# A change to a kernel

A Trainium2 kernel in Tile for eight cores. Each change is traced through the code before it is run; then its result is given, and at the end why.

## The inputs

From the reference program:

~~~python
D_MODEL = 2048
BATCH = 1
SEQ = 256
DEPTH = 1
MEM_LEN = 256
CHUNK = 64
EPS = 1e-6
GLA_HEADS = 4
GLA_DK = D_MODEL // 16
GLA_DV = D_MODEL // 8
GLA_QK = GLA_HEADS * GLA_DK
GLA_V = GLA_HEADS * GLA_DV
GLA_RANK = 16
GLA_TAU = 16.0
GDN_HEADS = 8
GDN_DK = D_MODEL // 16
GDN_DV = D_MODEL // 16
GDN_QK = GDN_HEADS * GDN_DK
GDN_V = GDN_HEADS * GDN_DV
CONV_W = 4
XA_HEADS = 4
XA_DH = D_MODEL // 8
XA_W = XA_HEADS * XA_DH
N_BRANCH = 3
D_FF = ((8 * D_MODEL // 3 + 255) // 256) * 256
IN_SIZES = (GLA_QK, GLA_QK, GLA_V, GLA_RANK, GLA_V,
            2 * GDN_QK + GDN_V, GDN_HEADS, GDN_HEADS, GDN_V,
            XA_W, N_BRANCH * D_MODEL)
W_IN_COLS = sum(IN_SIZES)
kernel_name = "hybrid_gla_gdn_memxattn_macaron"
~~~

## The kernel

This version passes the check below.

~~~python
import ml_dtypes
import numpy as np
import concourse.bass as bass
from concourse import mybir
BF = mybir.dt.bfloat16
F32 = mybir.dt.float32
OP = mybir.AluOpType
AF = mybir.ActivationFunctionType
AX = mybir.AxisListType
GROUPS = [list(range(8))]
D = 2048
EPS = 1e-6
FF = 5632
FC = 704
SQ = 128 ** -0.5
BIG = float(2.0 ** 52)
DEPTH = 4
ALL = ("core_a", "core_b", "hbm")
def input_shard_spec():
    return {
        "w_ffn1_down": (None, ALL, None),
        "w_ffn2_down": (None, ALL, None),
        "w_out": (None, ALL, None),
        "w_mem_kv": (None, None, ALL),
        "w_up_gla": (None, None, ALL),
        "w_up_gdn": (None, None, ALL),
        "w_up_xa": (None, None, ALL),
    }
def _constants():
    i = np.arange(128)
    j, f = i[:, None], i[None, :]
    eye = (j == f)
    upper = (j <= f)
    same16 = (j // 16) == (f // 16)
    def off_upper(b):
        return ((j // (2 * b)) == (f // (2 * b))) & ((j // b) % 2 == 0) & ((f // b) % 2 == 1)
    mats = [
        eye,
        upper,
        np.ones((128, 128)),
        -1.0 * (same16 & (j > f)),
        -1.0 * (same16 & (j < f)),
        off_upper(16),
        off_upper(32),
        off_upper(64),
    ]
    return np.concatenate([np.asarray(m, np.float32) for m in mats], axis=1).astype(ml_dtypes.bfloat16)
def kernel(tc, ins, outs):
    nc = tc.nc
    out = outs[0]
    PE, DVE, ACT, POOL, SP = nc.tensor, nc.vector, nc.scalar, nc.gpsimd, nc.sync
    def tt(o, a, b, op, eng=None):
        return (eng or DVE).tensor_tensor(out=o, in0=a, in1=b, op=op)
    def ts(o, a, s1, s2, op0, op1=None, eng=None):
        if op1 is None:
            return (eng or DVE).tensor_scalar(out=o, in0=a, scalar1=s1, scalar2=None, op0=op0)
        return (eng or DVE).tensor_scalar(out=o, in0=a, scalar1=s1, scalar2=s2, op0=op0, op1=op1)
    def stt(o, a, s, b, op0, op1):
        return DVE.scalar_tensor_tensor(out=o, in0=a, scalar=s, in1=b, op0=op0, op1=op1)
    tab = {"load": None, "acts": []}
    def order(after, before):
        tc.add_manual_dep(
            after.ins, before.ins.name,
            mybir.DependencyInfo(mybir.DependencyClass.NoSync, mybir.DependencyReason.SCHED_ONLY),
            reason="table")
    def table(name):
        ld = ACT.preload_act_table_set(name)
        for a in tab["acts"]:
            order(ld, a)
        tab["load"], tab["acts"] = ld, []
    def act(o, a, f, **kw):
        r = ACT.activation(out=o, in_=a, func=f, **kw)
        if f in (AF.Exp, AF.Ln, AF.Silu):
            order(r, tab["load"])
            tab["acts"].append(r)
        return r
    def mm(o, l, r, start=True, stop=True):
        return PE.matmul(o, lhsT=l, rhs=r, start=start, stop=stop)
    def rsqrt(o, a, scale=1.0, tmp=None):
        t = o if tmp is None else tmp
        act(t, a, AF.Ln, scale=scale, bias=epsc[:])
        act(o, t, AF.Exp, scale=-0.5)
    def sigmoid(o, a, shape):
        n = int(np.prod(shape[1:]))
        t = T("sgt", [128, 384], F32)[0:shape[0], 0:n]
        if len(shape) == 3:
            t = t.rearrange("p (a b) -> p a b", a=shape[1])
        ts(t, a, -40.0, None, OP.max)
        act(t, t, AF.Exp, scale=-1.0)
        act(t, t, AF.Ln, bias=1.0)
        act(o, t, AF.Exp, scale=-1.0)
    pools = [
        tc.sbuf_pool(name="sb", bufs=1),
        tc.psum_pool(name="acc", bufs=4),
        tc.psum_pool(name="sm", bufs=4),
    ]
    sb = pools[0].__enter__()
    accp = pools[1].__enter__()
    smp = pools[2].__enter__()
    def T(name, shape, dt=BF, tag=None, **kw):
        return sb.tile(shape, dt, name=name, tag=tag or name, **kw)
    def acc(shape, dt=F32):
        return accp.tile(shape, dt, name="acc", tag="acc")
    def small(shape, dt=F32):
        return smp.tile(shape, dt, name="sm", tag="sm")
    epsc = T("epsc", [128, 1], F32)
    DVE.memset(epsc[:], EPS)
    cp = POOL.partition_id()
    ps_ = SP.partition_id()
    pv = DVE.partition_id()
    wd = []
    def wdma(o, i):
        d = SP.dma_start(out=o, in_=i)
        if len(wd) >= DEPTH:
            tc.add_manual_dep(
                d.ins, wd[-DEPTH].ins.name,
                mybir.DependencyInfo(mybir.DependencyClass.Sync, mybir.DependencyReason.DATA),
                reason="pace")
        wd.append(d)
        return d
    table("natural_log_exp_and_others")
    xt = [T("xt%d" % t, [128, D]) for t in range(2)]
    for t in range(2):
        wdma(xt[t][:], ins["x"][0, t * 128:(t + 1) * 128, :])
    cst = T("cst", [128, 8, 128])
    cdram = nc.inline_tensor(_constants(), name="cmats")
    POOL.dma_start(out=cst[:].rearrange("p a b -> p (a b)"), in_=cdram[:, :])
    vrow = T("vrow", [112, 128])
    for n, k in enumerate(("n_ffn1_pre", "n_ffn1_post", "n_mix_pre", "mem_norm", "n_mix_post", "n_ffn2_pre", "n_ffn2_post")):
        POOL.dma_start(out=vrow[n * 16:(n + 1) * 16, :], in_=ins[k][0, :].rearrange("(r c) -> r c", c=128))
    hg, eh = cp // 2, cp % 2
    v2 = T("v2", [16, 128])
    DVE.memset(v2[:], 0.0)
    for s in range(3):
        POOL.dma_start(out=v2[4 * s:4 * s + 4, :], in_=ins["gdn_conv"][0, :, bass.ds(cp * 128 + s * 1024, 128)])
    POOL.dma_start(out=v2[12:13, :], in_=ins["gla_b_lr"][0:1, bass.ds(hg * 128, 128)])
    POOL.dma_start(out=v2[13:14, :], in_=ins["gla_norm"][0:1, bass.ds(eh * 128, 128)])
    POOL.dma_start(out=v2[14:15, :], in_=ins["gdn_norm"][0:1, :])
    wlr2 = T("wlr2", [16, 128])
    POOL.dma_start(out=wlr2[:], in_=ins["gla_w_lr2"][0, :, bass.ds(hg * 128, 128)])
    gsc = T("gsc", [128, 2])
    POOL.dma_start(out=gsc[:, 0:1], in_=ins["gdn_a_log"][0, bass.ds(cp, 1)].partition_broadcast(128))
    POOL.dma_start(out=gsc[:, 1:2], in_=ins["gdn_dt_bias"][0, bass.ds(cp, 1)].partition_broadcast(128))
    xo = T("xo", [32, D], tag="wup1")
    for h in range(2):
        POOL.dma_start(out=xo[16 * h:16 * h + 16, :], in_=ins["x"][0, bass.ds(cp * 16 + h * 128, 16), :])
    def load_gu(w, name):
        wgu = [T("%s%d" % (name, g), [128, 4, 2, FC], tag="g%d" % g) for g in range(4)]
        for kt in range(16):
            wdma(wgu[kt // 4][:, kt % 4], w[0, kt * 128:(kt + 1) * 128, :].rearrange("p (g c) -> p g c", g=2)[:, :, bass.ds(ps_ * FC, FC)])
        return wgu
    wgu = load_gu(ins["w_ffn1_gu"], "wgu")
    wdn = T("wdn", [128, 6, D], tag="N")
    for k in range(5):
        wdma(wdn[:, k, :], ins["w_ffn1_down"][0, k * 128:(k + 1) * 128, :])
    wdma(wdn[0:64, 5, :], ins["w_ffn1_down"][0, 640:704, :])
    memt = [None, None]
    eye, upper, ones = cst[:, 0, :], cst[:, 1, :], cst[:, 2, :]
    nb16l = cst[:, 3, :]
    mstack = cst[:, 4:8, :]
    f32c = T("f32c", [128, 3, 128], F32)
    DVE.tensor_copy(f32c[:], cst[:, 0:3, :])
    eyef, upperf, onesf = f32c[:, 0, :], f32c[:, 1, :], f32c[:, 2, :]
    onD = T("onD", [128, 3, 128])
    DVE.memset(onD[:, 0, :], 1.0 / D)
    DVE.memset(onD[:, 1, :], 1.0 / 256)
    DVE.memset(onD[:, 2, :], 1.0 / 128)
    pt = small([128, 128], BF)
    PE.transpose(pt[:, 0:112], vrow[:], eye[0:112, 0:112])
    vcol = T("vcol", [128, 112], F32)
    DVE.tensor_copy(vcol[:], pt[:, 0:112])
    pre1, post1, premix, gmem, postmix, pre2, post2 = (vcol[:, 16 * n:16 * n + 16] for n in range(7))
    xw = T("xw", [128, 16, 256], tag="A8")
    def transposed(dst, src, gains):
        for g in range(4):
            p = small([128, 4, 256], BF)
            for d in range(4):
                k = 4 * g + d
                for t in range(2):
                    PE.transpose(p[:, d, t * 128:(t + 1) * 128], src[t][:, k * 128:(k + 1) * 128], eye)
            for d in range(4):
                k = 4 * g + d
                if d % 2 == 0:
                    ts(dst[:, k, :], p[:, d, :], gains[:, k:k + 1], None, OP.mult)
                else:
                    act(dst[:, k, :], p[:, d, :], AF.Copy, scale=gains[:, k:k + 1])
    transposed(xw, xt, pre1)
    def row_stats(src, name):
        col = T(name + "c", [128, 2], F32)
        row = T(name + "r", [128, 256], F32, tag="rowst")
        for t in range(2):
            junk = T("junk", [128, D], BF, tag="wup0")
            act(junk[:], src[t][:], AF.Square, accum_out=col[:, t:t + 1])
        rsqrt(col[:], col[:], scale=1.0 / D)
        p = small([128, 256])
        for t in range(2):
            cb = T("cb", [128, 128], F32, tag="yw", bufs=2)
            ts(cb[:], onesf, col[:, t:t + 1], None, OP.mult)
            mm(p[:, t * 128:(t + 1) * 128], cb[:], eyef)
        DVE.tensor_copy(row[:], p[:])
        return col, row
    _, rB = row_stats(xt, "rx")
    table("silu_and_others")
    ts(post1, post1, 0.5, None, OP.mult)
    ts(post2, post2, 0.5, None, OP.mult)
    p2 = small([128, 128], BF)
    PE.transpose(p2[:, 0:16], v2[:], eye[0:16, 0:16])
    v2c = T("v2c", [128, 16], F32)
    DVE.tensor_copy(v2c[:], p2[:, 0:16])
    blr, glan, gdnn = v2c[:, 12:13], v2c[:, 13:14], v2c[:, 14:15]
    ts(v2c[:, 13:15], v2c[:, 13:15], SQ, None, OP.mult)
    dg = T("dg", [128, 12, 128])
    for n in range(12):
        ts(dg[:, n, :], eye, v2c[:, n:n + 1], None, OP.mult)
    dtc = T("dtc", [128, 1], F32)
    DVE.tensor_copy(dtc[:], gsc[:, 1:2])
    xoT = T("xoT", [128, 16, 32])
    p3 = small([128, 16, 32], BF)
    for k in range(16):
        PE.transpose(p3[:, k, :], xo[:, k * 128:(k + 1) * 128], eye[0:32, 0:32])
    DVE.tensor_copy(xoT[:], p3[:])
    def wg(kt, m, g):
        return wgu[kt // 4][:, kt % 4, g, m * 128:(m + 1) * 128]
    def pack_tail(name):
        wtl = T(name, [128, 16, 2, 64], tag="w_r")
        for g in range(4):
            DVE.tensor_copy(wtl[:, 4 * g:4 * g + 4], wgu[g][:, :, :, 640:704])
        return lambda kt: wtl[:, kt].rearrange("p g c -> p (g c)")
    actT = T("actT", [128, 6, 256])
    def ffn1_gu():
        pairs = [acc([128, 2, 256]) for _ in range(4)] + [small([128, 2, 256])]
        tail = small([128, 256])
        def step(m, kt):
            if m < 5:
                for g in range(2):
                    mm(pairs[m][:, g, :], wg(kt, m, g), xw[:, kt, :],
                       start=kt == 0 and g == 0, stop=kt == 15 and g == 1)
            else:
                mm(tail[:], wtail(kt), xw[:, kt, :], start=kt == 0, stop=kt == 15)
        wtail = pack_tail("wtl")
        for kt in range(12):
            for m in range(5):
                step(m, kt)
        for m in range(6):
            for kt in range(12 if m < 5 else 0, 16):
                step(m, kt)
        for m in range(6):
            gs = T("gs", [128, 256], F32, tag="yw", bufs=2)
            us = T("us", [128, 256], BF, tag="sq", bufs=2)
            if m < 5:
                tt(gs[:], pairs[m][:, 0, :], rB[:], OP.mult)
                act(gs[:], gs[:], AF.Silu)
                tt(us[:], pairs[m][:, 1, :], rB[:], OP.mult)
                tt(actT[:, m, :], gs[:], us[:], OP.mult)
            else:
                tt(gs[:], tail[:], rB[:], OP.mult)
                act(gs[0:64], gs[0:64], AF.Silu)
                tt(actT[0:64, 5, :], gs[0:64], gs[64:128], OP.mult)
    def down(h, wk):
        ps = [acc([128, 4, 128]) for _ in range(4)]
        def step(k, d):
            r = 64 if k == 5 else 128
            mm(ps[d // 4][:, d % 4, :], wk(k)[0:r, d * 128:(d + 1) * 128], actT[0:r, k, h * 128:(h + 1) * 128],
               start=k == 0 and d % 4 == 0, stop=k == 4 and d % 4 == 3)
        for k in (0, 1, 2, 3, 5):
            for d in range(16):
                step(k, d)
        for d in range(16):
            step(4, d)
        return ps
    snd = [T("snd%d" % h, [128, 8, 256]) for h in range(2)]
    rcv = [T("rcv%d" % h, [128, 8, 256]) for h in range(2)]
    def exchange(dst, src, mode, pat, h):
        with tc.collective(replica_groups=GROUPS, shared_outs=[dst], sems=1, stream="s%d" % h) as cc:
            (r,) = cc.sems
            inc = cc.remote_dma_broadcast_einops(dst, src, remote_sem=r, **{mode: pat})
            cc.wait_inc(r, inc, acquire=[dst])
    def scatter(h, ps):
        for b in range(4):
            o = snd[h][:].rearrange("p r (d t) -> p d r t", d=16)[:, 4 * b:4 * b + 4]
            i = ps[b][:].rearrange("p d (r t) -> p d r t", r=8)
            if b % 2 == 0:
                DVE.tensor_copy(o, i)
            else:
                ACT.copy(o, i)
        exchange(rcv[h][:], snd[h][:], "rearrange", "R p S f -> S p R f", h)
    usnd = [T("usnd%d" % h, [128, 256]) for h in range(2)]
    uu = [[T("u%d_%d" % (s, h), [128, 8, 256], tag="u%d" % h) for h in range(2)] for s in range(2)]
    def b16(col):
        return col.unsqueeze(2).broadcast_to([128, 16, 16])
    def rtok(r):
        return r.unsqueeze(1).broadcast_to([128, 16, 16])
    def rms_row(sq, n, mat):
        p = small([128, 16])
        for d in range(16):
            mm(p[:], mat, sq[:, d * 16:(d + 1) * 16], start=d == 0, stop=d == 15)
        r = T("rr", [128, 16], F32, bufs=4)
        rsqrt(r[:], p[:])
        return r
    def post(h, wpost, res, hnew):
        y = small([128, 256])
        for r in range(8):
            mm(y[:], eye, rcv[h][:, r, :], start=r == 0, stop=r == 7)
        sq = T("sq", [128, 256], BF, bufs=2)
        act(sq[:], y[:], AF.Square)
        yw = T("yw", [128, 16, 16], F32, bufs=2)
        tt(yw[:], y[:].rearrange("p (d t) -> p d t", d=16), b16(wpost), OP.mult)
        r = rms_row(sq, 16, onD[:, 0, :])
        tt(yw[:], yw[:], rtok(r[:]), OP.mult)
        tt(hnew, yw[:], res, OP.add)
    def prenorm(h, hcur, wpre, dst):
        sq = T("sq2", [128, 16, 16], BF, tag="sq", bufs=2)
        act(sq[:], hcur, AF.Square)
        hw = T("hw", [128, 16, 16], F32, tag="yw", bufs=2)
        tt(hw[:], hcur, b16(wpre), OP.mult)
        r = rms_row(sq[:].rearrange("p d t -> p (d t)"), 16, onD[:, 0, :])
        tt(usnd[h][:].rearrange("p (d t) -> p d t", d=16), hw[:], rtok(r[:]), OP.mult)
        exchange(dst[:], usnd[h][:], "repeat", "R p f -> S p R f", h)
    h1 = [T("h1_%d" % h, [128, 16, 16], F32) for h in range(2)]
    h2 = [T("h2_%d" % h, [128, 16, 16], F32) for h in range(2)]
    ffn1_gu()
    table("natural_log_exp_and_others")
    for h in range(2):
        ps = down(h, lambda k: wdn[:, k, :])
        scatter(h, ps)
    for h in range(2):
        post(h, post1, xoT[:, :, 16 * h:16 * h + 16], h1[h][:])
        prenorm(h, h1[h][:], premix, uu[0][h])
    wmem = T("wmem", [128, 16, 256], tag="M")
    memt = [T("memt%d" % t, [128, D], tag="xt%d" % t) for t in range(2)]
    for t in range(2):
        wdma(memt[t][:], ins["mem"][0, t * 128:(t + 1) * 128, :])
    wdma(wmem[:], ins["w_mem_kv"][0].rearrange("(k p) c -> p k c", p=128))
    memw = T("memw", [128, 16, 256], tag="A8")
    transposed(memw, memt, gmem)
    _, rM = row_stats(memt, "rm")
    kv = T("kv", [128, 2, 256])
    for b in range(2):
        p = acc([128, 256])
        for kt in range(16):
            mm(p[:], wmem[:, kt, b * 128:(b + 1) * 128], memw[:, kt, :], start=kt == 0, stop=kt == 15)
        tt(kv[:, b, :], p[:], rM[:], OP.mult)
    kvall = T("kvall", [128, 8, 512], tag="A8")
    exchange(kvall[:], kv[:].rearrange("p b m -> p (b m)"), "repeat", "R p f -> S p R f", 0)
    mkT = T("mkT", [128, 2, 256])
    mvT = T("mvT", [128, 2, 256])
    DVE.tensor_copy(mkT[:].rearrange("p b m -> p (b m)"), kvall[:, bass.ds(pv // 2, 1), :].rearrange("p a f -> p (a f)"))
    DVE.tensor_copy(mvT[:].rearrange("p b m -> p (b m)"), kvall[:, bass.ds(pv // 2 + 4, 1), :].rearrange("p a f -> p (a f)"))
    mv = T("mv", [128, 2, 256])
    p = small([128, 2, 256], BF)
    for b in range(2):
        for m in range(2):
            PE.transpose(p[:, m, b * 128:(b + 1) * 128], mvT[:, b, m * 128:(m + 1) * 128], eye)
    DVE.tensor_copy(mv[:], p[:])
    win = ins["w_in"][0].rearrange("(k p) c -> p k c", p=128)
    def wcols(t, j, off, n):
        wdma(t[:, j, :, :], win[:, :, bass.ds(off, n)])
        return t[:, j]
    hs = ps_ // 2
    pr = [T("wpr%d" % g, [128, 2, 16, 128], tag="g%d" % g) for g in range(3)]
    w_dk = wcols(pr[0], 0, ps_ * 128 + 4112, 128)
    wsm = T("wsm", [128, 16, 32])
    wdma(wsm[:, :, 0:16], win[:, :, 2048:2064])
    wdma(wsm[:, :, 16:32], win[:, :, 6160:6176])
    w_dq = wcols(pr[0], 1, ps_ * 128 + 3088, 128)
    w_dv = wcols(pr[1], 0, ps_ * 128 + 5136, 128)
    w_lk = wcols(pr[1], 1, hs * 128 + 512, 128)
    w_lq = wcols(pr[2], 0, hs * 128, 128)
    w_lv = wcols(T("w_lv", [128, 1, 16, 256], tag="g3"), 0, hs * 256 + 1024, 256)
    w_xq = wcols(T("w_xq", [128, 1, 16, 256]), 0, hs * 256 + 7200, 256)
    w_z = wcols(pr[2], 1, ps_ * 128 + 6176, 128)
    w_r = wcols(T("w_r", [128, 1, 16, 128]), 0, ps_ * 128 + 2064, 128)
    wgate = T("wgate", [128, 16, 3, 256], tag="N")
    for b in range(3):
        wdma(wgate[:, :, b, :], win[:, :, bass.ds(ps_ * 256 + 8224 + 2048 * b, 256)])
    ea = T("ea", [128, 1], F32)
    act(ea[:], gsc[:, 0:1], AF.Exp)
    xr = T("xr", [128, 3, 3 + 256])
    DVE.memset(xr[:, :, 0:3], 0.0)
    Sg = T("Sg", [128, 256])
    Sd = T("Sd", [128, 128])
    opay = [T("opay%d" % h, [128, 384]) for h in range(2)]
    oall = [T("oall%d" % h, [128, 8, 384], tag="xt%d" % h) for h in range(2)]
    def W(name, shape, dt=F32, bufs=1, tag=None):
        return T(name, shape, dt, bufs=bufs, tag=tag)
    def bh(ap, n):
        return ap.unsqueeze(1).broadcast_to([128, n, ap.shape[1]])
    class Half:
        pass
    def proj(h):
        s = Half()
        u = uu[0][h]
        def ut(kt):
            return u[:].rearrange("p r (d t) -> p r d t", d=16)[:, :, kt, :]
        def feat(w, o, c0=0):
            for kt in range(16):
                mm(o, w[:, kt, c0:c0 + 128], ut(kt), start=kt == 0, stop=kt == 15)
        s.ut, s.feat = ut, feat
        for n, w in ((1, w_dk), (0, w_dq), (2, w_dv)):
            p = acc([128, 128])
            feat(w, p[:])
            ACT.copy(xr[:, n, 3 + h * 128:3 + (h + 1) * 128], p[:])
            if n == 1:
                p = acc([32, 128])
                for kt in range(16):
                    mm(p[:], wsm[:, kt, :], ut(kt), start=kt == 0, stop=kt == 15)
                s.smf = W("smf", [32, 128], F32)
                ACT.copy(s.smf[:], p[:])
                s.lrT = W("lrT", [16, 128], BF, bufs=2)
                DVE.tensor_copy(s.lrT[:], p[0:16, :])
                p = small([128, 32])
                PE.transpose(p[:], s.smf[:], eyef[0:32, 0:32])
                s.smt = W("smt", [128, 32], F32, bufs=2)
                DVE.tensor_copy(s.smt[:], p[:])
        p = acc([128, 2, 128])
        feat(w_lq, p[:, 0, :])
        feat(w_lk, p[:, 1, :])
        s.lqk = W("lqk", [128, 2, 128], BF, bufs=2)
        ACT.copy(s.lqk[:], p[:])
        p = acc([128, 2, 128])
        for b in range(2):
            feat(w_lv, p[:, b, :], 128 * b)
        lvT = W("lvT", [128, 2, 128], BF)
        ACT.copy(lvT[:], p[:])
        p = small([128, 256], BF)
        for b in range(2):
            PE.transpose(p[:, b * 128:(b + 1) * 128], lvT[:, b, :], eye)
        s.lv = W("lv", [128, 256], BF, bufs=2)
        ACT.copy(s.lv[:], p[:])
        us = W("usel", [128, 4, 256], BF)
        DVE.tensor_copy(us[:].rearrange("p r f -> p (r f)"),
                        u[:, bass.ds((pv % 2) * 4, 4), :].rearrange("p r f -> p (r f)"))
        p = acc([128, 2, 64])
        for b in range(2):
            for kt in range(16):
                mm(p[:, b, :], w_xq[:, kt, b * 128:(b + 1) * 128],
                   us[:].rearrange("p r (d t) -> p r d t", d=16)[:, :, kt, :], start=kt == 0, stop=kt == 15)
        s.xq = W("xq", [128, 2, 64], BF, bufs=2)
        ACT.copy(s.xq[:], p[:])
        return s
    def gated(h, s):
        p = acc([128, 2, 128])
        s.feat(w_z, p[:, 0, :])
        s.feat(w_r, p[:, 1, :])
        e = W("zre", [128, 2, 128], BF)
        sigmoid(e[:], p[:], [128, 2, 128])
        s.zz = W("zz", [128, 2, 128], BF, bufs=2)
        stt(s.zz[:, 0, :], p[:, 0, :], gdnn, e[:, 0, :], OP.mult, OP.mult)
        stt(s.zz[:, 1, :], p[:, 1, :], glan, e[:, 1, :], OP.mult, OP.mult)
    def gdn(h, s):
        cps = small([128, 3, 128])
        for n in (1, 0, 2):
            for w in range(4):
                x = xr[:, n, h * 128 + w:h * 128 + w + 128]
                m = dg[:, 4 * n + w, :]
                if n == 2:
                    mm(cps[:, 2, :], x, m, start=w == 0, stop=w == 3)
                else:
                    mm(cps[:, n, :], m, x, start=w == 0, stop=w == 3)
        e = W("ce", [128, 3, 128], BF)
        sigmoid(e[:], cps[:], [128, 3, 128])
        sil = W("sil", [128, 3, 128], BF)
        tt(sil[:], cps[:], e[:], OP.mult)
        sq = W("csq", [128, 2, 128], BF)
        act(sq[:], sil[:, 0:2, :], AF.Square)
        p = small([128, 2, 128])
        mm(p[:], ones, sq[:])
        rs = W("crs", [128, 2, 128], BF)
        rsqrt(rs[:], p[:], tmp=W("rtmp", [128, 256], tag="sgt")[:].rearrange("p (a b) -> p a b", a=2))
        qk = W("qk", [128, 2, 128], BF)
        tt(qk[:], sil[:, 0:2, :], rs[:], OP.mult)
        qT, kT = qk[:, 0, :], qk[:, 1, :]
        ba = W("ba", [128, 2])
        DVE.tensor_copy(ba[:].unsqueeze(2), s.smt[:, 16:32].rearrange("p (b a) -> p b a", b=2)[:, :, bass.ds(pv, 1)])
        bet = W("bet", [128, 1])
        sigmoid(bet[:], ba[:, 0:1], [128, 1])
        l = W("gl1", [128, 1])
        act(l[:], ba[:, 1:2], AF.Abs, bias=dtc[:])
        act(l[:], l[:], AF.Exp, scale=-1.0)
        act(l[:], l[:], AF.Ln, bias=1.0)
        mx = W("gmx", [128, 1])
        ts(mx[:], ba[:, 1:2], dtc[:], 0.0, OP.add, OP.max)
        gn = W("gn", [128, 1])
        stt(gn[:], l[:], mx[:], ea[:], OP.add, OP.mult)
        gb = W("gb", [128, 2, 128])
        act(gb[:, 0, :], onesf, AF.Copy, scale=gn[:])
        act(gb[:, 1, :], onesf, AF.Copy, scale=bet[:])
        pg = small([128, 3, 128])
        mm(pg[:, 0, :], gb[:, 0, :], upperf)
        mm(pg[:, 1, :], gb[:, 1, :], eyef)
        mm(pg[:, 2, 0:1], upperf, gn[:])
        G = W("Gcol", [128, 2])
        DVE.tensor_copy(G[:, 0:1], pg[:, 2, 0:1])
        ts(G[:, 1:2], pg[:, 0, 127:128], -1.0, None, OP.mult)
        X = W("X", [128, 2, 128], BF)
        ts(X[:, 0, :], pg[:, 0, :], G[:, 0:1], 0.0, OP.subtract, OP.max)
        ts(X[:, 1, :], pg[:, 0, :], G[:, 0:1], 0.0, OP.subtract, OP.min)
        act(X[:, 0, :], X[:, 0, :], AF.Exp, scale=-1.0)
        act(X[:, 1, :], X[:, 1, :], AF.Exp)
        tt(X[:, 0, :], X[:, 0, :], upper, OP.mult)
        tt(X[:, 1, :], X[:, 1, :], nb16l, OP.mult)
        pk = small([128, 2, 128])
        mm(pk[:], kT, qk[:])
        at = W("at", [128, 128], BF)
        tt(at[:], pk[:, 0, :], X[:, 0, :], OP.mult)
        ar = W("ar", [128, 128], BF)
        tt(ar[:], pk[:, 1, :], X[:, 0, :], OP.mult)
        tt(ar[:], ar[:], pg[:, 1, :], OP.mult)
        L = W("L", [128, 5, 128], BF)
        stt(L[:, 0, :], pk[:, 1, :], bet[:], X[:, 1, :], OP.mult, OP.mult)
        tt(L[:, 1:5, :], bh(ar[:], 4), mstack, OP.mult)
        TT = W("TT0", [128, 2, 128], BF, bufs=4, tag="TT")
        tt(TT[:], L[:, 0:2, :], bh(eye, 2), OP.add)
        def update(TT, P, n):
            pu = small([128, 2, 128])
            mm(pu[:, 0, :], TT[:, 1, :], P[:, 0, :])
            mm(pu[:, 1, :], P[:, 0, :], TT[:, 1, :])
            T2 = W("TT%d" % n, [128, 2, 128], BF, bufs=4, tag="TT")
            tt(T2[:], TT[:], pu[:], OP.add)
            return T2
        cur = L[:, 0:2, :]
        for n in range(3):
            w = 2 if n < 2 else 1
            pp = small([128, 2, 128])
            mm(pp[:, 0, :], cur[:, 1, :], cur[:, 0, :])
            if n < 2:
                mm(pp[:, 1, :], cur[:, 0, :], cur[:, 1, :])
            P = W("P%d" % n, [128, 2, 128], BF, bufs=2, tag="PP")
            ACT.copy(P[:, 0:w, :], pp[:, 0:w, :])
            TT = update(TT, P, n + 1)
            cur = P
        for n in range(3):
            px = small([128, 128])
            mm(px[:], L[:, 2 + n, :], TT[:, 0, :])
            Xm = W("Xm%d" % n, [128, 128], BF, bufs=2, tag="Xm")
            ACT.copy(Xm[:], px[:])
            pu = small([128, 2, 128])
            if n < 2:
                mm(pu[:, 0, :], TT[:, 1, :], Xm[:])
            mm(pu[:, 1, :], Xm[:], TT[:, 1, :])
            T2 = W("TM%d" % n, [128, 2, 128], BF, bufs=4, tag="TT")
            lo = 0 if n < 2 else 1
            tt(T2[:, lo:2, :], TT[:, lo:2, :], pu[:, lo:2, :], OP.subtract)
            TT = T2
        R = W("R", [128, 128], BF)
        if h == 0:
            act(R[:], sil[:, 2, :], AF.Copy, scale=bet[:])
        else:
            ng = W("ng", [128, 1])
            act(ng[:], G[:, 0:1], AF.Exp, scale=-1.0)
            ts(ng[:], ng[:], -1.0, None, OP.mult)
            pks = small([128, 128])
            mm(pks[:], kT, Sd[:])
            rv = W("rv", [128, 128], BF)
            stt(rv[:], pks[:], ng[:], sil[:, 2, :], OP.mult, OP.add)
            act(R[:], rv[:], AF.Copy, scale=bet[:])
        pvn = small([128, 128])
        mm(pvn[:], TT[:, 1, :], R[:])
        Vn = W("Vn", [128, 128], BF)
        ACT.copy(Vn[:], pvn[:])
        po = small([128, 128])
        mm(po[:], Vn[:], at[:], start=True, stop=h == 0)
        if h == 1:
            eg = W("eg", [128, 128], BF)
            act(eg[:], pg[:, 0, :], AF.Exp, scale=-1.0)
            qe = W("qe", [128, 128], BF)
            tt(qe[:], qT, eg[:], OP.mult)
            mm(po[:], Sd[:], qe[:], start=False, stop=True)
        else:
            dc = W("dc", [128, 1])
            act(dc[:], G[:, 0:1], AF.Exp, bias=G[:, 1:2])
            Vd = W("Vd", [128, 128], BF)
            act(Vd[:], pvn[:], AF.Copy, scale=dc[:])
            pkt = small([128, 128], BF)
            PE.transpose(pkt[:], kT, eye)
            kt_ = W("ktok", [128, 128], BF)
            DVE.tensor_copy(kt_[:], pkt[:])
            pS = small([128, 128])
            mm(pS[:], kt_[:], Vd[:])
            ACT.copy(Sd[:], pS[:])
        osq = W("osq", [128, 128], BF)
        act(osq[:], po[:], AF.Square, scale=SQ)
        pr = small([128, 128])
        mm(pr[:], onD[:, 2, :], osq[:])
        rr = W("orr", [128, 128], BF)
        rsqrt(rr[:], pr[:], tmp=W("rtmp", [128, 256], tag="sgt")[:, 0:128])
        tt(rr[:], rr[:], po[:], OP.mult)
        tt(opay[h][:, 128:256], rr[:], s.zz[:, 0, :], OP.mult)
    def gla(h, s):
        pg = small([128, 128])
        mm(pg[:], wlr2[:], s.lrT[:])
        l = W("ll", [128, 128])
        act(l[:], pg[:], AF.Abs, bias=blr)
        act(l[:], l[:], AF.Exp, scale=-1.0)
        act(l[:], l[:], AF.Ln, bias=1.0)
        mn = W("lmn", [128, 128])
        ts(mn[:], pg[:], blr, 0.0, OP.add, OP.min)
        tt(l[:], l[:], mn[:], OP.subtract)
        P = W("lP", [128, 128])
        DVE.tensor_tensor_scan(out=P[:], data0=onesf, data1=l[:], initial=0.0, op0=OP.mult, op1=OP.add)
        md = W("lmd", [128, 5])
        ts(md[:, 0:4], P[:, 15:128:32], 1.0 / 16, None, OP.mult)
        ts(md[:, 4:5], P[:, 127:128], -1.0 / 16, None, OP.mult)
        nmd = W("lnmd", [128, 4])
        ts(nmd[:], P[:, 15:128:32], -1.0 / 16, None, OP.mult)
        eq = W("leq", [128, 128], BF)
        ek = W("lek", [128, 4, 128], BF)
        for a in range(4):
            act(eq[:, 32 * a:32 * a + 32], P[:, 32 * a:32 * a + 32], AF.Exp, scale=-1.0 / 16, bias=md[:, a:a + 1])
            act(ek[:, a, :], P[:], AF.Exp, scale=1.0 / 16, bias=nmd[:, a:a + 1])
        q, k = s.lqk[:, 0, :], s.lqk[:, 1, :]
        qd = W("lqd", [128, 128], BF)
        stt(qd[:], eq[:], BIG, q, OP.min, OP.mult)
        kd = W("lkd", [128, 4, 128], BF)
        stt(kd[:], ek[:], BIG, bh(k, 4), OP.min, OP.mult)
        pa = small([128, 128])
        for a in range(4):
            mm(pa[:, 32 * a:32 * a + 32], kd[:, a, :], qd[:, 32 * a:32 * a + 32])
        at = W("lat", [128, 128], BF)
        tt(at[:], pa[:], upper, OP.mult)
        po = small([128, 2, 128])
        if h == 1:
            eqi = W("leqi", [128, 128], BF)
            act(eqi[:], P[:], AF.Exp, scale=-1.0 / 16)
            qi = W("lqi", [128, 128], BF)
            tt(qi[:], eqi[:], q, OP.mult)
        for b in range(2):
            mm(po[:, b, :], s.lv[:, b * 128:(b + 1) * 128], at[:], start=True, stop=h == 0)
            if h == 1:
                mm(po[:, b, :], Sg[:, b * 128:(b + 1) * 128], qi[:], start=False, stop=True)
        if h == 0:
            ekl = W("lekl", [128, 128], BF)
            act(ekl[:], P[:], AF.Exp, scale=1.0 / 16, bias=md[:, 4:5])
            kl = W("lkl", [128, 128], BF)
            tt(kl[:], ekl[:], k, OP.mult)
            pk = small([128, 128], BF)
            PE.transpose(pk[:], kl[:], eye)
            klt = W("lklt", [128, 128], BF)
            DVE.tensor_copy(klt[:], pk[:])
            pS = small([128, 256])
            mm(pS[:], klt[:], s.lv[:])
            ACT.copy(Sg[:], pS[:])
        osq = W("losq", [128, 2, 128], BF)
        act(osq[:], po[:], AF.Square, scale=SQ)
        pr = small([128, 128])
        for b in range(2):
            mm(pr[:], onD[:, 1, :], osq[:, b, :], start=b == 0, stop=b == 1)
        rr = W("lrr", [128, 128], BF)
        rsqrt(rr[:], pr[:], tmp=W("rtmp", [128, 256], tag="sgt")[:, 0:128])
        os_ = W("los", [128, 2, 128], BF)
        ACT.copy(os_[:], po[:])
        tt(rr[:], rr[:], os_[:].rearrange("p b t -> p (b t)")[:, bass.ds((pv % 2) * 128, 128)], OP.mult)
        tt(opay[h][:, 0:128], rr[:], s.zz[:, 1, :], OP.mult)
    def xa(h, s):
        pS = small([64, 256])
        for b in range(2):
            mm(pS[:], s.xq[:, b, :], mkT[:, b, :], start=b == 0, stop=b == 1)
        mx = W("xmx", [64, 2])
        DVE.tensor_reduce(out=mx[:, 0:1], in_=pS[:], axis=AX.X, op=OP.max)
        ts(mx[:, 0:1], mx[:, 0:1], -1.0 / 16, None, OP.mult)
        P = W("xP", [64, 256], BF)
        act(P[:], pS[:], AF.Exp, scale=1.0 / 16, bias=mx[:, 0:1], accum_out=mx[:, 1:2])
        ri = W("xri", [64, 1])
        DVE.reciprocal(out=ri[:], in_=mx[:, 1:2])
        Pb = W("xPb", [64, 256], BF)
        act(Pb[:], P[:], AF.Copy, scale=ri[:])
        pt = small([128, 2, 64], BF)
        for m in range(2):
            PE.transpose(pt[:, m, :], Pb[:, m * 128:(m + 1) * 128], eye[0:64, 0:64])
        PT = W("xPT", [128, 2, 64], BF)
        DVE.tensor_copy(PT[:], pt[:])
        po = small([128, 2, 64])
        for b in range(2):
            for m in range(2):
                mm(po[:, b, :], mv[:, m, b * 128:(b + 1) * 128], PT[:, m, :], start=m == 0, stop=m == 1)
        ACT.copy(opay[h][:, 256:384].rearrange("p (b t) -> p b t", b=2), po[:])
    def gates(h, s):
        s.sg = []
        for b in range(3):
            p = acc([128, 2, 128])
            for d in range(2):
                for kt in range(16):
                    mm(p[:, d, :], wgate[:, kt, b, d * 128:(d + 1) * 128], s.ut(kt), start=kt == 0, stop=kt == 15)
            g = W("sg%d" % b, [128, 2, 128], BF, bufs=2)
            sigmoid(g[:], p[:], [128, 2, 128])
            s.sg.append(g)
    hv = []
    for h in range(2):
        s = proj(h)
        hv.append(s)
        gated(h, s)
        xa(h, s)
        gla(h, s)
        gdn(h, s)
        exchange(oall[h][:], opay[h][:], "repeat", "R p f -> S p R f", h)
    for h in range(2):
        gates(h, hv[h])
    wup = []
    for b, (k, tag) in enumerate((("w_up_gla", "wup0"), ("w_up_gdn", "wup1"), ("w_up_xa", "wup2"))):
        t = T("wup%d" % b, [128, 8, 256], tag=tag)
        wdma(t[:], ins[k][0].rearrange("(k p) c -> p k c", p=128))
        wup.append(t)
    wout = T("wout", [128, 2, D], tag="M")
    wdma(wout[:], ins["w_out"][0].rearrange("(k p) c -> p k c", p=128))
    wgu = load_gu(ins["w_ffn2_gu"], "wgv")
    wdn2 = T("wdn2", [128, 6, D], tag="N")
    for k in range(5):
        wdma(wdn2[:, k, :], ins["w_ffn2_down"][0, k * 128:(k + 1) * 128, :])
    wdma(wdn2[0:64, 5, :], ins["w_ffn2_down"][0, 640:704, :])
    def mix(h, s):
        mixT = W("mixT", [128, 2, 128], BF)
        m = []
        for b in (0, 2, 1):
            p = acc([128, 2, 128])
            for d in range(2):
                for k in range(8):
                    if b < 2:
                        r = oall[h][:, k, 128 * b:128 * b + 128]
                    else:
                        r = oall[h][:, 2 * (k // 2):2 * (k // 2) + 2, 256 + 64 * (k % 2):320 + 64 * (k % 2)]
                    mm(p[:, d, :], wup[b][:, k, d * 128:(d + 1) * 128], r, start=k == 0, stop=k == 7)
            t = W("mx%d" % b, [128, 2, 128], BF, tag=("ce", "sil", "lek")[b])
            tt(t[:], p[:], s.sg[b][:], OP.mult)
            m.append(t)
        tt(m[0][:], m[0][:], m[1][:], OP.add)
        tt(mixT[:], m[0][:], m[2][:], OP.add)
        ps = [acc([128, 4, 128]) for _ in range(4)]
        for d in range(16):
            for k in range(2):
                mm(ps[d // 4][:, d % 4, :], wout[:, k, d * 128:(d + 1) * 128], mixT[:, k, :], start=k == 0, stop=k == 1)
        scatter(h, ps)
    for h in range(2):
        mix(h, hv[h])
    for h in range(2):
        post(h, postmix, h1[h][:], h2[h][:])
        prenorm(h, h2[h][:], pre2, uu[1][h])
    wtail = pack_tail("wtl2")
    def ffn2_gu(h):
        u = uu[1][h]
        def ut(kt):
            return u[:].rearrange("p r (d t) -> p r d t", d=16)[:, :, kt, :]
        c = slice(h * 128, (h + 1) * 128)
        for m in range(6):
            p = acc([128, 2, 128])
            gs = T("gs", [128, 256], F32, tag="yw", bufs=2)
            if m < 5:
                for g in range(2):
                    for kt in range(16):
                        mm(p[:, g, :], wg(kt, m, g), ut(kt), start=kt == 0, stop=kt == 15)
                sigmoid(gs[:, 0:128], p[:, 0, :], [128, 128])
                tt(gs[:, 0:128], gs[:, 0:128], p[:, 0, :], OP.mult)
                tt(actT[:, m, c], gs[:, 0:128], p[:, 1, :], OP.mult)
            else:
                for kt in range(16):
                    mm(p[:, 0, :], wtail(kt), ut(kt), start=kt == 0, stop=kt == 15)
                sigmoid(gs[0:64, 0:128], p[0:64, 0, :], [64, 128])
                tt(gs[0:64, 0:128], gs[0:64, 0:128], p[0:64, 0, :], OP.mult)
                tt(actT[0:64, 5, c], gs[0:64, 0:128], p[64:128, 0, :], OP.mult)
    for h in range(2):
        ffn2_gu(h)
    fin = [T("fin%d" % h, [128, 8, 256], tag="u%d" % h) for h in range(2)]
    for h in range(2):
        ps = down(h, lambda k: wdn2[:, k, :])
        scatter(h, ps)
    for h in range(2):
        ho = T("ho", [128, 16, 16], BF, tag="usnd%d" % h)
        post(h, post2, h2[h][:], ho[:])
        p = small([128, 2, 128], BF)
        for g in range(2):
            PE.transpose(p[:, g, :], ho[:, 8 * g:8 * g + 8, :].rearrange("p d t -> p (d t)"), eye)
        fs = T("fs", [128, 256], BF, tag="sq", bufs=2)
        DVE.tensor_copy(fs[:], p[:].rearrange("p g d -> p (g d)"))
        exchange(fin[h][:], fs[:], "repeat", "R p f -> S p R f", h)
        o = out[0, h * 128:(h + 1) * 128, :].rearrange("(r t) (g b i) -> g b t r i", r=8, g=2, b=8)
        i = fin[h][:].rearrange("p r (g i) -> g p r i", g=2)
        for g in range(2):
            for b in range(8):
                (SP if b % 2 == 0 else ACT).dma_start(out=o[g, b], in_=i[g, 16 * b:16 * b + 16])
    for p in reversed(pools):
        p.__exit__(None, None, None)
~~~

## The check

Each version is built for the chip and then run in the instruction-level simulator with its race detector on. The run must end, and the outputs must be finite and agree with the reference within bounds. A version can fail by a data race, a semaphore race, a deadlock, NaN or inf, wrong values, a read of memory that it has not written, or a refusal by the build. The simulator fills memory that was never written with NaN and refuses most reads of bytes that still belong to an earlier tile. Tile gives a tile its slot at its first write; tiles of one tag take their slots in the order in which the code first writes them, while other ready work may be reordered; a deadlock over slots is found when the kernel is built. The race detector takes semaphore waits and drains, with what follows from them, as order. Queue order serves between TensorE's matmuls and transposes, except in the row-tile case below; on another engine it does not order a compute instruction's write after an earlier compute instruction's read, whatever the distance. It also counts as data races, when nothing orders them, two engines on one PSUM bank and 32-partition quadrant, reads included; two matmuls from different row tiles of one tiling mode into one bank and quadrant; and two Pool instructions in which different Q7 cores both read or both write the same 16 partitions, the cores being counted from each operand's start partition. A wait on an engine's compute instruction covers its earlier compute instructions. Most reads of SBUF or PSUM bytes last written under another tensor's name are refused, padding included.

## Change 1, to the kernel above

~~~diff
--- before.py
+++ after.py
@@ -14,7 +14,7 @@
 FC = 704
 SQ = 128 ** -0.5
 BIG = float(2.0 ** 52)
-DEPTH = 4
+DEPTH = 3
 ALL = ("core_a", "core_b", "hbm")
 def input_shard_spec():
     return {
@@ -80,9 +80,9 @@
         t = o if tmp is None else tmp
         act(t, a, AF.Ln, scale=scale, bias=epsc[:])
         act(o, t, AF.Exp, scale=-0.5)
-    def sigmoid(o, a, shape):
+    def sigmoid(o, a, shape, tmp=None):
         n = int(np.prod(shape[1:]))
-        t = T("sgt", [128, 384], F32)[0:shape[0], 0:n]
+        t = (tmp or T)("sgt", [128, 384], F32)[0:shape[0], 0:n]
         if len(shape) == 3:
             t = t.rearrange("p (a b) -> p a b", a=shape[1])
         ts(t, a, -40.0, None, OP.max)
@@ -120,14 +120,16 @@
         return d
     table("natural_log_exp_and_others")
     xt = [T("xt%d" % t, [128, D]) for t in range(2)]
-    for t in range(2):
-        wdma(xt[t][:], ins["x"][0, t * 128:(t + 1) * 128, :])
+    def load_x(c):
+        for t in range(2):
+            wdma(xt[t][:, c * 512:(c + 1) * 512], ins["x"][0, t * 128:(t + 1) * 128, c * 512:(c + 1) * 512])
     cst = T("cst", [128, 8, 128])
     cdram = nc.inline_tensor(_constants(), name="cmats")
-    POOL.dma_start(out=cst[:].rearrange("p a b -> p (a b)"), in_=cdram[:, :])
+    ACT.dma_start(out=cst[:, 0, :], in_=cdram[:, 0:128])
     vrow = T("vrow", [112, 128])
     for n, k in enumerate(("n_ffn1_pre", "n_ffn1_post", "n_mix_pre", "mem_norm", "n_mix_post", "n_ffn2_pre", "n_ffn2_post")):
-        POOL.dma_start(out=vrow[n * 16:(n + 1) * 16, :], in_=ins[k][0, :].rearrange("(r c) -> r c", c=128))
+        ACT.dma_start(out=vrow[n * 16:(n + 1) * 16, :], in_=ins[k][0, :].rearrange("(r c) -> r c", c=128))
+    ACT.dma_start(out=cst[:, 1:8, :].rearrange("p a b -> p (a b)"), in_=cdram[:, 128:1024])
     hg, eh = cp // 2, cp % 2
     v2 = T("v2", [16, 128])
     DVE.memset(v2[:], 0.0)
@@ -144,12 +146,14 @@
     xo = T("xo", [32, D], tag="wup1")
     for h in range(2):
         POOL.dma_start(out=xo[16 * h:16 * h + 16, :], in_=ins["x"][0, bass.ds(cp * 16 + h * 128, 16), :])
-    def load_gu(w, name):
+    def load_gu(w, name, before=None):
         wgu = [T("%s%d" % (name, g), [128, 4, 2, FC], tag="g%d" % g) for g in range(4)]
         for kt in range(16):
+            if before is not None and kt % 2 == 0 and kt < 8:
+                before(kt // 2)
             wdma(wgu[kt // 4][:, kt % 4], w[0, kt * 128:(kt + 1) * 128, :].rearrange("p (g c) -> p g c", g=2)[:, :, bass.ds(ps_ * FC, FC)])
         return wgu
-    wgu = load_gu(ins["w_ffn1_gu"], "wgu")
+    wgu = load_gu(ins["w_ffn1_gu"], "wgu", load_x)
     wdn = T("wdn", [128, 6, D], tag="N")
     for k in range(5):
         wdma(wdn[:, k, :], ins["w_ffn1_down"][0, k * 128:(k + 1) * 128, :])
@@ -330,7 +334,8 @@
     memt = [T("memt%d" % t, [128, D], tag="xt%d" % t) for t in range(2)]
     for t in range(2):
         wdma(memt[t][:], ins["mem"][0, t * 128:(t + 1) * 128, :])
-    wdma(wmem[:], ins["w_mem_kv"][0].rearrange("(k p) c -> p k c", p=128))
+    for k in range(0, 16, 8):
+        wdma(wmem[:, k:k + 8, :], ins["w_mem_kv"][0].rearrange("(k p) c -> p k c", p=128)[:, k:k + 8, :])
     memw = T("memw", [128, 16, 256], tag="A8")
     transposed(memw, memt, gmem)
     _, rM = row_stats(memt, "rm")
@@ -354,7 +359,8 @@
     DVE.tensor_copy(mv[:], p[:])
     win = ins["w_in"][0].rearrange("(k p) c -> p k c", p=128)
     def wcols(t, j, off, n):
-        wdma(t[:, j, :, :], win[:, :, bass.ds(off, n)])
+        for k in range(0, 16, 8):
+            wdma(t[:, j, k:k + 8, :], win[:, k:k + 8, bass.ds(off, n)])
         return t[:, j]
     hs = ps_ // 2
     pr = [T("wpr%d" % g, [128, 2, 16, 128], tag="g%d" % g) for g in range(3)]
@@ -372,7 +378,8 @@
     w_r = wcols(T("w_r", [128, 1, 16, 128]), 0, ps_ * 128 + 2064, 128)
     wgate = T("wgate", [128, 16, 3, 256], tag="N")
     for b in range(3):
-        wdma(wgate[:, :, b, :], win[:, :, bass.ds(ps_ * 256 + 8224 + 2048 * b, 256)])
+        for k in range(0, 16, 8):
+            wdma(wgate[:, k:k + 8, b, :], win[:, k:k + 8, bass.ds(ps_ * 256 + 8224 + 2048 * b, 256)])
     ea = T("ea", [128, 1], F32)
     act(ea[:], gsc[:, 0:1], AF.Exp)
     xr = T("xr", [128, 3, 3 + 256])
@@ -381,8 +388,33 @@
     Sd = T("Sd", [128, 128])
     opay = [T("opay%d" % h, [128, 384]) for h in range(2)]
     oall = [T("oall%d" % h, [128, 8, 384], tag="xt%d" % h) for h in range(2)]
+    scr = [T("scr%d" % n, [128, w], BF, tag=t) for n, (t, w) in enumerate((("A8", 4096), ("snd1", 2048), ("rcv1", 2048)))]
+    free = [[t, 0] for t in scr]
+    rings, where = {}, {"half": 0}
+    class View:
+        def __init__(self, ap):
+            self.ap = ap
+        def __getitem__(self, k):
+            return self.ap if k == slice(None) else self.ap[k]
+    def carve(shape, dt):
+        n = int(np.prod(shape[1:]))
+        words = n * (2 if dt is F32 else 1)
+        f = next(f for f in free if f[1] + words <= f[0].shape[1])
+        ap = f[0][0:shape[0], f[1]:f[1] + words]
+        f[1] += words
+        if dt is F32:
+            ap = ap.bitcast(F32)
+        if len(shape) == 3:
+            ap = ap.rearrange("p (a b) -> p a b", a=shape[1])
+        return View(ap)
     def W(name, shape, dt=F32, bufs=1, tag=None):
-        return T(name, shape, dt, bufs=bufs, tag=tag)
+        if where["half"] == 0:
+            return T(name, shape, dt, bufs=bufs, tag=tag)
+        ring = rings.setdefault(tag or name, [0, []])
+        if len(ring[1]) < bufs:
+            ring[1].append(carve(shape, dt))
+        ring[0] += 1
+        return ring[1][(ring[0] - 1) % bufs]
     def bh(ap, n):
         return ap.unsqueeze(1).broadcast_to([128, n, ap.shape[1]])
     class Half:
@@ -458,7 +490,7 @@
                 else:
                     mm(cps[:, n, :], m, x, start=w == 0, stop=w == 3)
         e = W("ce", [128, 3, 128], BF)
-        sigmoid(e[:], cps[:], [128, 3, 128])
+        sigmoid(e[:], cps[:], [128, 3, 128], W)
         sil = W("sil", [128, 3, 128], BF)
         tt(sil[:], cps[:], e[:], OP.mult)
         sq = W("csq", [128, 2, 128], BF)
@@ -466,14 +498,14 @@
         p = small([128, 2, 128])
         mm(p[:], ones, sq[:])
         rs = W("crs", [128, 2, 128], BF)
-        rsqrt(rs[:], p[:], tmp=W("rtmp", [128, 256], tag="sgt")[:].rearrange("p (a b) -> p a b", a=2))
+        rsqrt(rs[:], p[:], tmp=W("rtmp", [128, 384], tag="sgt")[:, 0:256].rearrange("p (a b) -> p a b", a=2))
         qk = W("qk", [128, 2, 128], BF)
         tt(qk[:], sil[:, 0:2, :], rs[:], OP.mult)
         qT, kT = qk[:, 0, :], qk[:, 1, :]
         ba = W("ba", [128, 2])
         DVE.tensor_copy(ba[:].unsqueeze(2), s.smt[:, 16:32].rearrange("p (b a) -> p b a", b=2)[:, :, bass.ds(pv, 1)])
         bet = W("bet", [128, 1])
-        sigmoid(bet[:], ba[:, 0:1], [128, 1])
+        sigmoid(bet[:], ba[:, 0:1], [128, 1], W)
         l = W("gl1", [128, 1])
         act(l[:], ba[:, 1:2], AF.Abs, bias=dtc[:])
         act(l[:], l[:], AF.Exp, scale=-1.0)
@@ -499,13 +531,17 @@
         act(X[:, 1, :], X[:, 1, :], AF.Exp)
         tt(X[:, 0, :], X[:, 0, :], upper, OP.mult)
         tt(X[:, 1, :], X[:, 1, :], nb16l, OP.mult)
+        Xb = W("Xb", [128, 128], BF)
+        tt(Xb[:], X[:, 0, :], pg[:, 1, :], OP.mult)
+        if h == 1:
+            eg = W("eg", [128, 128], BF)
+            act(eg[:], pg[:, 0, :], AF.Exp, scale=-1.0)
         pk = small([128, 2, 128])
         mm(pk[:], kT, qk[:])
         at = W("at", [128, 128], BF)
         tt(at[:], pk[:, 0, :], X[:, 0, :], OP.mult)
         ar = W("ar", [128, 128], BF)
-        tt(ar[:], pk[:, 1, :], X[:, 0, :], OP.mult)
-        tt(ar[:], ar[:], pg[:, 1, :], OP.mult)
+        tt(ar[:], pk[:, 1, :], Xb[:], OP.mult)
         L = W("L", [128, 5, 128], BF)
         stt(L[:, 0, :], pk[:, 1, :], bet[:], X[:, 1, :], OP.mult, OP.mult)
         tt(L[:, 1:5, :], bh(ar[:], 4), mstack, OP.mult)
@@ -561,8 +597,6 @@
         po = small([128, 128])
         mm(po[:], Vn[:], at[:], start=True, stop=h == 0)
         if h == 1:
-            eg = W("eg", [128, 128], BF)
-            act(eg[:], pg[:, 0, :], AF.Exp, scale=-1.0)
             qe = W("qe", [128, 128], BF)
             tt(qe[:], qT, eg[:], OP.mult)
             mm(po[:], Sd[:], qe[:], start=False, stop=True)
@@ -583,7 +617,7 @@
         pr = small([128, 128])
         mm(pr[:], onD[:, 2, :], osq[:])
         rr = W("orr", [128, 128], BF)
-        rsqrt(rr[:], pr[:], tmp=W("rtmp", [128, 256], tag="sgt")[:, 0:128])
+        rsqrt(rr[:], pr[:], tmp=W("rtmp", [128, 384], tag="sgt")[:, 0:128])
         tt(rr[:], rr[:], po[:], OP.mult)
         tt(opay[h][:, 128:256], rr[:], s.zz[:, 0, :], OP.mult)
     def gla(h, s):
@@ -646,7 +680,7 @@
         for b in range(2):
             mm(pr[:], onD[:, 1, :], osq[:, b, :], start=b == 0, stop=b == 1)
         rr = W("lrr", [128, 128], BF)
-        rsqrt(rr[:], pr[:], tmp=W("rtmp", [128, 256], tag="sgt")[:, 0:128])
+        rsqrt(rr[:], pr[:], tmp=W("rtmp", [128, 384], tag="sgt")[:, 0:128])
         os_ = W("los", [128, 2, 128], BF)
         ACT.copy(os_[:], po[:])
         tt(rr[:], rr[:], os_[:].rearrange("p b t -> p (b t)")[:, bass.ds((pv % 2) * 128, 128)], OP.mult)
@@ -691,7 +725,9 @@
         gated(h, s)
         xa(h, s)
         gla(h, s)
+        where["half"] = h
         gdn(h, s)
+        where["half"] = 0
         exchange(oall[h][:], opay[h][:], "repeat", "R p f -> S p R f", h)
     for h in range(2):
         gates(h, hv[h])
@@ -701,12 +737,15 @@
         wdma(t[:], ins[k][0].rearrange("(k p) c -> p k c", p=128))
         wup.append(t)
     wout = T("wout", [128, 2, D], tag="M")
-    wdma(wout[:], ins["w_out"][0].rearrange("(k p) c -> p k c", p=128))
+    for k in range(2):
+        wdma(wout[:, k, :], ins["w_out"][0, k * 128:(k + 1) * 128, :])
     wgu = load_gu(ins["w_ffn2_gu"], "wgv")
     wdn2 = T("wdn2", [128, 6, D], tag="N")
     for k in range(5):
         wdma(wdn2[:, k, :], ins["w_ffn2_down"][0, k * 128:(k + 1) * 128, :])
     wdma(wdn2[0:64, 5, :], ins["w_ffn2_down"][0, 640:704, :])
+    snd[1] = T("snd1b", [128, 8, 256], tag="snd1")
+    rcv[1] = T("rcv1b", [128, 8, 256], tag="rcv1")
     def mix(h, s):
         mixT = W("mixT", [128, 2, 128], BF)
         m = []
~~~

### Trace

1. Hunks, in order.
   - `DEPTH` goes from 4 to 3, which changes the pacing of `wdma`.
   - `sigmoid` takes a `tmp` allocator for tag `sgt`.
   - `x` is loaded by `load_x(c)` in 512-column chunks, called from `load_gu`.
   - `cst` (two parts) and `vrow` move from the POOL queue to the ACT queue.
   - `wmem`, `wcols`, `wgate` and `wout` loads are split.
   - New tiles `scr0/1/2` use tags `A8`, `snd1`, `rcv1`. `View`, `carve` and a new `W` serve `gdn(1)`.
   - `rtmp` widens from 256 to 384 columns.
   - `Xb` is new, `eg` moves earlier, and `ar` becomes one multiply.
   - `where["half"]` is set around `gdn`.
   - `snd[1]` and `rcv[1]` are rebound to `snd1b` and `rcv1b`.

2. Pacing. `wd[-DEPTH]` is taken before the append, so DMA i waits for DMA i-3. Every edge points to an earlier DMA on the same SP queue. Can a slot wait close a cycle? `memt` needs the reads of `xt`, and those depend only on earlier loads. `wpr0` (tag `g0`) needs `ffn1_gu`, which depends on earlier loads. No load depends on a later one, so there is no cycle.

3. `load_x`. The condition `kt % 2 == 0 and kt < 8` holds at kt = 0, 2, 4, 6, giving c = 0, 1, 2, 3. The columns are 0:512, 512:1024, 1024:1536 and 1536:2048, for both t. All of `xt` is written before `transposed` and `row_stats` read it in the code. The second `load_gu` passes no `before`, so `xt` is not reloaded.

4. ACT DMAs. `cst[:, 0, :]` takes `cdram[:, 0:128]`, and `cst[:, 1:8, :]` takes 128:1024, which is 7 × 128 = 896 columns. Together they cover all eight matrices. The Trainium skill allows plain copies from ACT and reserves casts for GpSimd. The constants are bf16 on both sides. Could the norm gains be float32, so that `vrow` would need a cast? Their dtype is not printed. `x` and the weights that `wdma` loads reach bf16 tiles through SP, which also cannot cast, so those inputs are bf16. The gains most probably are too, but this stays a residue.

5. Split weight loads. `range(0, 16, 8)` gives k = 0 and 8, with `k:k + 8` covering 0:16 on both sides. `wout[:, k, :]` takes rows 0:128 and 128:256 of the 256 local rows, which matches `(k p) c -> p k c`. The shapes agree.

6. Does `gdn(1)` fit the carved space? In 2-byte words, first fit:
   - scr0 (4096): ce 384, sgt 768 → 1152, sil → 1536, csq → 1792, crs → 2048, qk → 2304, ba → 2308, bet → 2310, gl1 → 2312, gmx → 2314, gn → 2316, gb 512 → 2828, Gcol → 2832, X → 3088, Xb → 3216, eg → 3344, at → 3472, ar → 3600.
   - L (640) would reach 4240, so it goes to scr1: 640. TT0 goes to scr0: 3856.
   - P0 would reach 4112, so scr1: 896. TT1 1152, P1 1408, TT2 1664. P2 reuses P0. TT3 1920.
   - Xm0 goes to scr0: 3984. Xm1 would reach 4112, so scr1: 2048, exactly full and allowed by `<=`.
   - R goes to scr2: 128. ng goes to scr0: 3986. rv 256, Vn 384, qe 512, osq 640, orr 768 in scr2.
   `next` never runs out. Every F32 offset is even in 2-byte words, so it is 4-byte aligned, as the Trainium skill's operand alignment rule asks.

7. Rings. Do reused views lose live data? TM0 is the fifth TT and takes TT0's region while reading TT3. TM1 takes TT1's while reading TM0, and TM2 takes TT2's while reading TM1. TM2 writes only row 1, and `pvn` reads only `TT[:, 1, :]`. P2 overwrites P0 after `cur` has become P1. Xm2 overwrites Xm0 after its matmuls. Within one tile these are overlapping accesses, ordered by Tile's dependency tracking.
   Tags sharing a ring need one shape. `sgt` is always 384 F32 (hence the wider `rtmp`), TT and PP are [128, 2, 128], and Xm is [128, 128]. They agree.

8. `View`. `View[:]` passes `slice(None)` and returns the AP. Tuples such as `[0:128, 0:n]` go to `self.ap[k]`. The stored AP is bitcast once per carve, so writes and reads use the same view and dtype. Is any carved byte read before it is written? Each is written first: `ce` by `sigmoid`, `G` columns 0 and 1 separately, `gb` both rows, `L` rows 0 and 1:5, and P2 only row 0, with `update` reading only `P[:, 0, :]`. This closes.

9. Slots of the reused tags. `A8`: xw, memw, kvall, scr0. kvall's last reads are the copies to `mkT` and `mvT`, ahead of `gdn(1)`. `snd1`: snd1, scr1, snd1b, first written in ffn1's `scatter(1)`, `gdn(1)` and `mix(1)`. `rcv1` follows the same order. No old `snd1` or `rcv1` access follows in the code, because `scatter` and `post` index the lists at call time, after the rebinding. Sizes equal those of the old tiles: 8192, 4096 and 4096 bytes per partition.

10. Could a peer's remote write land in `rcv1b` while this core still uses scr2? A peer's `mix(1)` reads all of `oall[1]`, so it needs this core's `opay[1]`. The last write of `opay[1]` reads `rr`, the carved `orr`. The earlier scr2 values feed that chain: R, rv, Vn, qe and osq are consumed on the way. scr2 is therefore dead before any peer can send, and `shared_outs=[dst]` additionally goes through the collective's ready handling. The scr1 values are consumed by the same chain before `snd1b` is written.

11. `Xb` and `eg`. `tt(Xb, X[:, 0, :], pg[:, 1, :])` has one PSUM input, as does `tt(ar, pk[:, 1, :], Xb)`. The Trainium skill permits one per VectorE instruction. The product is the old one reassociated, with the bf16 intermediate moved. `eg` on ACT and `Xb` on DVE read the same bank of `pg`; it is one tile, so Tile serializes the two. `pg` is now released earlier, which eases the four `sm` slots. `eg` is masked by nothing new, and its formula is unchanged.

12. `where["half"]` is 1 only during the trace of `gdn(1)` and returns to 0 before the exchange. `mix` uses tags `ce`, `sil` and `lek` through `T`, with sizes no larger than those tags' other tiles. SBUF falls slightly: `eg`, `ng`, `rv` and `qe` leave the pool and `Xb` enters. `Sd`, written by `gdn(0)`, stays an ordinary tile.

13. Weighing. No fault was found. The riskiest new access is the use of `rcv1`'s slot, a remote destination, as scratch. It closes at the last multiply into `opay[h][:, 128:256]`, which every peer's `mix(1)` needs. The residues are the dtype of the norm gains on the ACT queue and the builder's treatment of the bitcast scratch views. The forecast is a pass.

Verdict before the run: it passes the check (chance of passing: 83 in 100).

### Result

The version passed the check.

## Why change 1 passed

A near version deadlocked:

~~~text
concourse.bass_interp.DeadlockException: Deadlock detected!
Tile scr1_1055 (needed by I-1911, InstTensorScalarPtr from kernel.py::59) is waiting for a slot of tag 'snd1' of pool 'sb' (bufs=1); all of that tag's slots are held by snd1_299.
Tile scr2_1056 (needed by I-1968, InstTensorTensor from kernel.py::53) is waiting for a slot of tag 'rcv1' of pool 'sb' (bufs=1); all of that tag's slots are held by rcv1_301.
If the tiles on a line above must be live at the same time, raise bufs= for their tag or give some of them another tag.
[cut]
~~~

From that version to this one:

~~~diff
--- before.py
+++ after.py
@@ -745,4 +745,6 @@
         wdma(wdn2[:, k, :], ins["w_ffn2_down"][0, k * 128:(k + 1) * 128, :])
     wdma(wdn2[0:64, 5, :], ins["w_ffn2_down"][0, 640:704, :])
+    snd[1] = T("snd1b", [128, 8, 256], tag="snd1")
+    rcv[1] = T("rcv1b", [128, 8, 256], tag="rcv1")
     def mix(h, s):
         mixT = W("mixT", [128, 2, 128], BF)
~~~

`gdn(1)` takes part of its scratch from `scr1` and `scr2`, which share the single slots of tags `snd1` and `rcv1` (pool `sb` has `bufs=1`). By Tile's rule, a release depends on every accessor of the tile, so a slot is freed only after the tile's last traced access. `scatter` and `post` look up `snd[h]` and `rcv[h]` when called.

The two added lines rebind `snd[1]` and `rcv[1]` before `mix(1)`. The first tiles' accesses therefore end with the first `scatter(1)`, its exchange and the first `post(1)`, all before `gdn(1)`. The order per tag is then first tile, scratch, `snd1b` or `rcv1b`.

Without those lines, the `scatter(1)` in `mix(1)`, the second `post(1)`, and the last `scatter(1)` and `post(1)` all use the old tiles. They cannot be released until `mix(1)` has run. That needs `oall[1]`, hence `opay[1]`, hence `gdn(1)`, which needs the slots. The message names this: `scr1_1055` and `scr2_1056` wait for slots held by `snd1_299` and `rcv1_301`.

I-1911 is likely the `stt` into `L`, the first tile carved from `scr1`. I-1968 is likely `tt(qe[:], qT, eg[:], OP.mult)`, whose inputs lie in `scr0`.

On a chip. No chip run of this version is shown, and a pass in the simulator leaves that open.

The trace in hindsight. The forecast was right. Step 9 decided it: the lists are indexed "at call time, after the rebinding"; the near version had the same lookup at call time but no rebinding. Step 6's packing recounts: `scr0` ends at 3986, `scr1` at 2048, `scr2` at 768, and the message's `stt` and `tt` fit that placement. Step 10 closes the remote write into `rcv1b` through `opay[1]`. Step 4's gain dtype rested on unprinted lines; the pass settles it for the build, and it settles step 13's doubt over the bitcast views for build and simulator. The last step ranked step 10's access as riskiest; the near run shows the slot's release was the one that broke.

To carry over. When scratch borrows a one-slot tag from a tile that later code still reaches through a list, check that the name is rebound to a new tile before the later uses are traced; otherwise the first tile's release waits on code that needs the scratch.
